# A change to a kernel

A Trainium2 kernel in Tile. Each change is traced through the code before it is run; then its result is given, and at the end why.

## The inputs

From the reference program:

~~~python
D_MODEL = 1024
BATCH = 1
SEQ = 2048
DEPTH = 1
D_MIX = D_MODEL
ATT_HEADS = 8
HEAD_DIM = 64
D_ATT = ATT_HEADS * HEAD_DIM
D_CONV = D_MIX - D_ATT
DILATED_PATTERNS = ((128, 1), (512, 4), (2048, 16))
ROPE_THETA = 500000.0
ROT_DIM = HEAD_DIM // 4
CONV_WIDTH = 31
N_MEM = 256
XATT_HEADS = 4
XATT_HEAD_DIM = D_MODEL // XATT_HEADS
D_FF = 4 * D_MODEL
D_IN = 3 * D_ATT + 2 * D_CONV
EPS = 1e-6
NEG_INF = -1e30
kernel_name = "hybrid_dilated_swa_conformer_encoder"
_drawn_inputs = setup_inputs
def setup_inputs(seed: int = 0) -> dict:
    key = jax.random.key(seed)
    ks = jax.random.split(key, 20)
    f32 = jnp.float32
    def w(k, shape, fan_in):
        return jax.random.normal(k, shape, f32) * (fan_in ** -0.5)
    def gain(k, shape):
        return 1.0 + 0.02 * jax.random.normal(k, shape, f32)
    return {
        "x": jax.random.normal(ks[0], (BATCH, SEQ, D_MODEL), f32),
        "mem": jax.random.normal(ks[1], (BATCH, N_MEM, D_MODEL), f32),
        "norm_mix_g": gain(ks[2], (DEPTH, D_MODEL)),
        "w_in": w(ks[3], (DEPTH, D_MODEL, D_IN), D_MODEL),
        "conv_w": w(ks[4], (DEPTH, CONV_WIDTH, D_CONV), CONV_WIDTH),
        "conv_b": 0.02 * jax.random.normal(ks[5], (DEPTH, D_CONV), f32),
        "conv_ln_g": gain(ks[6], (DEPTH, D_CONV)),
        "conv_ln_b": 0.02 * jax.random.normal(ks[7], (DEPTH, D_CONV), f32),
        "w_out": w(ks[8], (DEPTH, D_MIX, D_MODEL), D_MIX),
        "norm_x_g": gain(ks[9], (DEPTH, D_MODEL)),
        "norm_mem_g": gain(ks[10], (DEPTH, D_MODEL)),
        "w_xq": w(ks[11], (DEPTH, D_MODEL, D_MODEL), D_MODEL),
        "w_xk": w(ks[12], (DEPTH, D_MODEL, D_MODEL), D_MODEL),
        "w_xv": w(ks[13], (DEPTH, D_MODEL, D_MODEL), D_MODEL),
        "w_xo": w(ks[14], (DEPTH, D_MODEL, D_MODEL), D_MODEL),
        "norm_mlp_g": gain(ks[15], (DEPTH, D_MODEL)),
        "w_up": w(ks[16], (DEPTH, D_MODEL, D_FF), D_MODEL),
        "w_down": w(ks[17], (DEPTH, D_FF, D_MODEL), D_FF),
        "norm_final_g": gain(ks[18], (D_MODEL,)),
    }
def setup_inputs(seed=0):
    import zlib
    import numpy as np
    out = dict(_drawn_inputs(seed))
    spreads = {}
    factors = {'norm_mix_g': 5.658,
     'conv_b': 3.518,
     'conv_ln_g': 5.356,
     'conv_ln_b': 6.51,
     'norm_x_g': 8.0,
     'norm_mem_g': 8.0,
     'norm_mlp_g': 9.89,
     'norm_final_g': 8.463}
    for name, (base, spread) in spreads.items():
        noise = np.random.default_rng([zlib.crc32(name.encode()), seed]).standard_normal(out[name].shape)
        drawn = base * np.exp(spread * noise) if base else spread * noise
        out[name] = __import__('jax').numpy.asarray(drawn.astype(out[name].dtype))
    for name, factor in factors.items():
        out[name] = (out[name] * factor).astype(out[name].dtype)
    return out
~~~

## The kernel

This version passes the check below. Parts that the changes do not touch are left out, as marked.

~~~python
import math
from contextlib import ExitStack
from itertools import chain, islice
import numpy as np
import concourse.bass as bass
from concourse import mybir
from concourse.masks import make_identity
F32 = mybir.dt.float32
F32R = mybir.dt.float32r
F16 = mybir.dt.float16
BF16 = mybir.dt.bfloat16
I32 = mybir.dt.int32
# ... lines 13 to 17 left out
P = 128
S = 2048
D = 1024
H = 8
HD = 64
# ... lines 23 to 30 left out
KC = D // P
NG = S // 512
# ... lines 33 to 40 left out
def hybrid_layer(ctx, tc, A, out):
    nc = tc.nc
    ACT, DVE, POOL, PE = nc.scalar, nc.vector, nc.gpsimd, nc.tensor
    def pool(name, space=None, stack=ctx, side="left"):
        kw = {"reuse_waits": "tile", "side": side} if space is None else {"space": space}
        return stack.enter_context(tc.tile_pool(name=name, bufs=1, **kw))
# ... lines 47 to 49 left out
    top = pool("top", side="right")
    top.tile([P, 256], F32, name="tpad")
    cst = pool("cst")
    psp = pool("psp", PSUM)
    banks = {"mm": (0, 1, 2), "a": (3, 4), "b": (5, 6), "c": (7,), "mem": "b"}
    turn = {}
    def ps(kind, name, shape=(P, 512), dtype=F32):
        if isinstance(banks[kind], str):
            kind = banks[kind]
        n = turn.get(kind, 0)
        turn[kind] = n + 1
        return psp.tile(list(shape), dtype, tag=f"bank{banks[kind][n % len(banks[kind])]}", name=name)
    last = {}
    def after(stack, *names):
        for nm in names:
            if nm in last:
                stack.enter_context(tc.issue_after(last[nm].ins))
    def pinned(gen, *names):
        while True:
            with ExitStack() as st:
                after(st, *names)
                if next(gen, st) is st:
                    return
            yield
    def weave(main, *sides):
        due = [0.0] * len(sides)
        for _ in main:
            for i, (side, rate) in enumerate(sides):
                due[i] += rate
                while due[i] >= 1:
                    due[i] -= 1
                    next(side, None)
    def drain(*gens):
        for g in gens:
            for _ in g:
                pass
# ... lines 86 to 97 left out
    ust = [[dr.tile([P, 2 * 1024], F16, name=f"ust{fg}_{i}") for i in range(7)] for fg in range(10)]
# ... lines 99 to 129 left out
    def setup0():
        mvec = t2("mvec", F32, (8, P))
# ... lines 132 to 135 left out
    def setup():
        vecs, cwn = t2("vecs", F32, (64, P)), t2("cwn", F32, (32, DCONV))
        DVE.memset(vecs, 0.0)
        DVE.memset(cwn, 0.0)
        for nm, key in (("norm_mix_g", "mix"), ("norm_x_g", "x"), ("norm_mlp_g", "mlp"),
                        ("conv_b", "conv_b"), ("conv_ln_g", "ln_g"), ("conv_ln_b", "ln_b")):
            v = A[nm][0].rearrange("(k p) -> k p", p=P)
# ... lines 143 to 155 left out
    def gmax2(dst, cols):
        q = lp.tile([P, 8], F32, tag="nsq", name="gsq")
        m = lp.tile([P, 4], F32, tag="nsm", name="gsm")
        for i, c in enumerate(cols):
            DVE.tensor_tensor(q[:, 0:c.shape[1]], c, c, op=ALU.mult)
            DVE.tensor_reduce(m[:, i:i + 1], q[:, 0:c.shape[1]], axis=AX.X, op=ALU.max)
# ... lines 162 to 164 left out
        DVE.tensor_reduce(dst, pc[:, 0:n * P].rearrange("p (n m) -> p n m", n=n), axis=AX.X, op=ALU.max)
    p2n = [0]
    def pow2(mul, inv, ss, target, *names, of=None):
        with ExitStack() as st:
# ... lines 169 to 172 left out
            n = mul.shape[1]
            p2n[0] ^= 1
            v = p2s[:, 16 * p2n[0]:16 * p2n[0] + 16]
            DVE.tensor_scalar(v[:, 0:n], of, 1e-30, None, op0=ALU.max)
            POOL.tensor_tensor(v[:, 4:4 + n], v[:, 0:n], mhalf.to_broadcast([P, n]), op=ALU.pow)
            DVE.tensor_scalar(v[:, 8:8 + n], v[:, 4:4 + n], target, None, op0=ALU.mult)
            DVE.tensor_scalar(mul.bitcast(I32), v[:, 8:8 + n].bitcast(I32), 0x7F800000, None, op0=ALU.bitwise_and)
            DVE.reciprocal(inv, mul)
    def bcol(i):
        return bd[:, i:i + 1]
    S_UP, S_DN, S_OUT, S_A, S_B = (bcol(i) for i in range(5))
    I_UP, I_DN, I_OUT, I_A, I_B = (bcol(8 + i) for i in range(5))
    TC, TX, TM = (bcol(16 + i) for i in range(3))
    ITC, ITX, ITM = (bcol(20 + i) for i in range(3))
    K_OUT, K_A, K_B, K_UP, K_DN = (bcol(24 + i) for i in range(5))
# ... lines 188 to 194 stand in the diff
            ACT.activation(q, t, AF.Square, accum_out=acc2[:, i:i + 1])
        gens = [one(wcols(w_up, P * i), 8, i) for i in range(32)]
        gens += [one(wcols(w_out, 0, 1024, rows=(i, i + 1)), 1, 32 + i) for i in range(8)]
        gens += [one(w_down[P * i:P * i + P, :].unsqueeze(1), 1, 76 + i) for i in range(32)]
        yield from loads_ahead(gens, 2)
    def loads_ahead(gens, n=1):
        for g in gens[:n]:
            next(g)
        for i, g in enumerate(gens):
            if i + n < len(gens):
                next(gens[i + n])
            yield
            next(g, None)
    def sums_of(dst, spans, op):
        pc = ps("c", "sums")
        lo, hi = spans[0][0], spans[-1][1]
        PE.matmul(pc[:, 0:hi - lo], onesq, acc2[:, lo:hi], start=True, stop=True)
        for i, (a, b) in enumerate(spans):
            DVE.tensor_reduce(dst[i], pc[:, a - lo:b - lo], axis=AX.X, op=op[i])
    def bounds():
# ... lines 215 to 252 left out
        with ExitStack() as st:
            after(st, "dve")
            TS(v[:, 0:1], c[19], 1e-30, None, op0=ALU.max)
            POOL.tensor_tensor(v[:, 1:2], v[:, 0:1], mhalf, op=ALU.pow)
# ... lines 257 to 270 left out
    def side_scale():
        c = bd[:, 59:60]
        with ExitStack() as st:
            after(st, "pe", "dve")
            pc = ps("c", "asum")
            n = AS[1] - AS[0]
            PE.matmul(pc[:, 0:n], onesq, acc2[:, AS[0]:AS[1]], start=True, stop=True)
            DVE.tensor_reduce(c, pc[:, 0:n], axis=AX.X, op=ALU.add)
            DVE.tensor_scalar(c, c, 4.0, None, op0=ALU.mult)
        yield
        pow2(S_A, I_A, None, 32768.0, "dve", of=c)
        yield
# ... lines 283 to 310 left out
    def newton_rsqrt(dst, v, t):
        POOL.tensor_tensor(dst, v, mhalf.to_broadcast([P, v.shape[1]]), op=ALU.pow)
# ... lines 313 to 318 left out
    def wsplit2(wp, raw, name, scale, shape=(P, 8, P)):
# ... lines 320 to 336 left out
    def conv_load(c, n, alloc):
        u = alloc("u", (P, 542), f"cu{c}_{n}")
        dma(u, uscr[c][:, 512 * n:512 * n + 542])
        return u
    def conv_unit(c, n, alloc, u, kept=None):
        acc = alloc("acc" if kept is None else f"cs{c}", (P, 512), f"cacc{c}_{n}")
# ... lines 343 to 347 left out
        if kept is None:
            dma(cscr[c][:, 512 * n:512 * (n + 1)], acc)
        else:
            kept.append(acc)
        yield
    def conv_ln(n, alloc, cs=None):
# ... lines 354 to 356 left out
        for c in range(4 if load else 0):
            t = alloc(f"cs{c}", F32, f"lc{n}_{c}")
            dma(t, cscr[c][:, sl])
            cs.append(t)
        sm = alloc("sum", F32, f"lsum{n}")
        q = alloc("q", F32, f"lq{n}")
        col = [alloc(f"col{i}", F32, f"lcol{n}{i}", (P, 4)) for i in range(3)]
# ... lines 364 to 397 left out
        for c in range(4):
            if n:
                ht = (cs[c - 1] if c else alloc("hi", F32, f"lhl{n}")).bitcast(F16)
                th_, tl_ = ht[:, 0:512], ht[:, 512:1024]
            else:
                th_, tl_ = [cats[0][x, 4 + c] for x in "hl"]
            if n:
                ACT.activation(th_, cs[c], AF.Copy, scale=TC)
                DVE.scalar_tensor_tensor(tl_, cs[c], TC, th_, op0=ALU.mult, op1=ALU.subtract)
            else:
                POOL.tensor_scalar(cs[c], cs[c], TC, None, op0=ALU.mult)
                ACT.copy(th_, cs[c])
                POOL.tensor_tensor(tl_, cs[c], th_, op=ALU.subtract)
            for t, d in zip((th_, tl_), (cath, catl)) if n else ():
                dma(d[4 + c][:, sl], t)
            yield
    def flat(t):
        return t.rearrange("p h a b -> p (h a b)")
    ready = set()
    def prep(fgs, q, alloc):
# ... lines 418 to 423 stand in the diff
            late.clear()
        def hi(o, i):
            ACT.activation(o, i, AF.Copy, scale=S_UP if fg < 8 else S_A)
        def lo(o, i, h):
            DVE.scalar_tensor_tensor(o, i, S_UP if fg < 8 else S_A, h, op0=ALU.mult, op1=ALU.subtract)
        for fg in fgs:
            for j in range(2):
                nm = f"{fg}{j}"
                raw = [alloc(f"ch{i}", (P, 8, P), F32, f"pw{i}_{nm}") for i in range(2)]
                step()
                for i in range(2):
                    if fg < 8:
                        dma(raw[i], wcols(w_up, (4 * fg + 2 * i + j) * P), q)
                    else:
                        v = ascr[fg - 8].rearrange("p (h j k) n -> p h j k n", h=2, j=2)
                        dma(raw[i].rearrange("p (h k c) m -> p h k (c m)", h=2, k=2),
                            v[:, :, j, :, 256 * i:256 * i + 256], q)
                a11, a12, a21, a22 = (r[:, 4 * i:4 * i + 4] for r in raw for i in range(2))
# ... lines 442 to 456 stand in the diff
                yield
                step()
                DVE.tensor_tensor(a12, a12, a11, op=ALU.subtract)
                lo(t2[:, 1], raw[1], t2[:, 0])
# ... lines 461 to 477 stand in the diff
            ready.add(fg)
        step()
    early = ExitStack()
    wp = pool("weights")
    mems = ExitStack()
    xna = {3: pool("x3", stack=lin)}
    lp = pool("lin", stack=lin)
    lp.tile([P, 496], F32, name="lpad")
    xna.update({n: pool(f"x{n}", stack=early, side="right") for n in (0, 1)})
    wqk = pool("wqk", stack=early, side="right")
    mrw = pool("memraw", stack=mems, side="right")
    XH_ = {}
    XL_ = {}
    def xpool(part, i, n, name, shape=(P, 2, 512), dtype=F32R):
        return xna[n].tile(list(shape), dtype, tag=f"x{part}{i}", name=name)
# ... lines 493 to 515 left out
    def rstd_nat(sp, nat, name):
# ... lines 517 to 522 left out
        if name[0] == "x":
            DVE.tensor_reduce(acc2[:, 72 + int(name[1]):73 + int(name[1])], ss[:, 0:n], axis=AX.X, op=ALU.add)
# ... lines 525 to 528 left out
    def xprep(sp, ns):
        nat = xload(sp, ns[0])
        yield
        for n in ns:
# ... lines 533 to 541 left out
            for k in range(KC):
# ... lines 543 to 551 left out
                POOL.tensor_tensor(XL_[k, n], xv, XH_[k, n], op=ALU.subtract)
                yield
            nat = nxt
    def t2(name, dtype=F32, shape=(P, 512)):
        return lp.tile(list(shape), dtype, tag="t2", name=name, bufs=8)
    def memory(sp):
# ... lines 558 to 580 left out
        def wtiles(name, shape=(P, 8, P)):
            i = cnt[0] % 4
            cnt[0] += 1
            raw = (wp if i < 2 else mrw).tile(list(shape), F32, tag="raw", name=f"mraw_{name}", bufs=3 if i < 2 else 2)
            return [raw] + [wqk.tile(list(shape), F32R, tag=f"q{2 * i + e}", name=f"mw{e}_{name}") for e in range(2)]
        def split(src, name, shape=(P, 8, P)):
            raw, hi, lo = wtiles(name, shape)
            dma(raw, src)
            ACT.copy(hi, raw)
            DVE.tensor_tensor(lo, raw, f(hi), op=ALU.subtract)
            return hi, lo
# ... lines 592 to 622 left out
        for h in range(XH):
            wt, wts = wts, []
            for k2 in range(4):
# ... lines 626 to 632 left out
                ev = t2(f"ea{h}{k2}")
# ... lines 634 to 649 left out
        for h in range(XH):
            wt, wts = wts, []
            for mc in range(2):
                for nh in range(2):
# ... lines 654 to 660 left out
                    ev = t2(f"eb{h}{mc}{nh}")
# ... lines 662 to 673 left out
    def linear(wh, wl, n):
        pt = ps("mm", "lin")
        drain(linear_steps(pt, wh, wl, n))
        return pt
    def linear_steps(pt, wh, wl, n):
        for k in range(KC):
            a, b = (wh[k], wl[k]) if isinstance(wh, list) else (wh[:, k, :], wl[:, k, :])
# ... lines 681 to 683 left out
    def pipeline(*units, done):
# ... lines 685 to 687 left out
        for i, n in enumerate((4, 3, 1)):
            go(i, n - done[i] if i < 2 else n)
# ... lines 690 to 697 left out
    def glu(c, ns, fine=False):
        sig = {}
        def unit(x, c0):
            again = (x, c) in tiles_scaled
            if not again:
                raw = wp.tile([P, 8, P], F32, tag="raw", name=f"raw_{x}{c}{ns[0]}", bufs=3)
# ... lines 704 to 706 left out
                w = wp.tile([P, 2, 8, P], F16, tag="raw", name=f"wr_{x}{c}{ns[0]}", bufs=3)
# ... lines 708 to 717 left out
            for n in ns:
# ... lines 719 to 722 left out
                if x == "g":
                    sig[n] = t2(f"sig{c}_{n}")
                    last["act"] = ACT.activation(sig[n], pt, AF.Tanh, scale=wcol((x, c), 2))
                else:
                    u = t2(f"u{c}_{n}")
# ... lines 728 to 731 left out
    def vscale():
        for pr in range(4):
            sq = [t2(f"vsq{pr}{q}", F32, (P, 4, P)) for q in range(2)]
# ... lines 735 to 741 left out
            with ExitStack() as st:
# ... lines 743 to 748 left out
                POOL.tensor_tensor(v[:, 1:2], v[:, 0:1], mhalf, op=ALU.pow)
# ... lines 750 to 755 left out
    def lin_v(g, ns, again=False, fine=False):
        raws = []
        for e in range(0 if again else 2):
            raws.append(wp.tile([P, 8, P], F32, tag="raw", name=f"raw_v{g}{e}", bufs=3))
# ... lines 760 to 769 left out
        for e, raw in enumerate(raws):
# ... lines 771 to 777 left out
            POOL.tensor_tensor(wl[:, :, es], raw, wh[:, :, es], op=ALU.subtract)
        if not again and ns[-1] < NG - 1:
            dma(vscr, wv)
        yield
        for t in range(4 * ns[0], 4 * ns[-1] + 4):
# ... lines 783 to 790 left out
            POOL.memset(st[:, :, HD:HD + 2], 1.0)
# ... lines 792 to 800 left out
    def qk_load():
        v = w_in.rearrange("(k p) m -> p k m", p=P)
        def one(i, isq, kk):
            base = 0 if isq else DATT
            raw = wqk.tile([P, 2, 512], F32, tag=f"q{i}", name=f"qkw{i}")
# ... lines 806 to 815 left out
        with ExitStack() as st:
# ... lines 817 to 819 left out
            DVE.tensor_reduce(v[:, 0:2], pc[:, 0:8].rearrange("p (a b) -> p a b", a=2), axis=AX.X, op=ALU.add)
# ... lines 821 to 835 left out
    def lin_qk(isq, c):
        nm = f"{'q' if isq else 'k'}{c}"
# ... lines 838 to 841 left out
        if c == 0:
            for kk in range(4):
                t = (wqk if isq else lbk).tile([P, 2, 2, 512], F16, tag=f"q{kk}", name=f"qks{nm}{kk}")
# ... lines 845 to 848 left out
            for n in range(0 if isq else NG):
# ... lines 850 to 853 left out
        hi, lo = ([qkw[isq, k // 2][:, e, k % 2][:, P * c:P * c + P] for k in range(KC)]
# ... lines 855 to 859 left out
        if not isq:
            far = [lbk.tile([P, 16, 160], F16, tag=f"st{x}", name=f"st{x}_{nm}") for x in "hl"]
            for t in far:
                POOL.memset(t[:, :, 0:PADI], 0.0)
                POOL.memset(t[:, :, PADI + P:], 0.0)
        ev = qks[:, 14 + z:15 + z]
        for n in range(NG):
            pt = linear(hi, lo, n)
            if c == 0:
                ct, sw = t2(f"ct_{nm}{n}"), t2(f"sw_{nm}{n}")
# ... lines 870 to 872 left out
                POOL.tensor_tensor(sw, sw, ropes[n, 1], op=ALU.mult)
                POOL.tensor_tensor(ct, ct, sw, op=ALU.add)
# ... lines 875 to 877 left out
            if isq:
                o = lbk.tile([P, 512], F16, tag="qh", name=f"qh_{nm}{n}", bufs=3)
                l = lbk.tile([P, 512], F16, tag="ql", name=f"ql_{nm}{n}", bufs=3)
# ... lines 881 to 890 left out
            if n == NG - 1:
# ... lines 892 to 894 left out
    def ln_tiles(pl):
        def alloc(role, dtype, name, shape=(P, 512)):
            if role[:3] == "col":
                return pl.tile(list(shape), F32, tag="cl_" + role, name=name)
            return pl.tile(list(shape), dtype, tag="u", name=name, bufs=2)
        return alloc
    def conv_units(pl, n, cs=(0, 1, 2, 3), ahead=True, kept=None):
        def alloc(role, shape, name):
            return pl.tile(list(shape), F32, tag=role, name=name, bufs=1 if role[:2] == "cs" else 2)
        u = conv_load(cs[0], n, alloc)
        yield
        yield
        for i, c in enumerate(cs):
            nxt = conv_load(cs[i + 1], n, alloc) if ahead and i + 1 < len(cs) else None
            yield from conv_unit(c, n, alloc, u, kept)
            u = nxt or (conv_load(cs[i + 1], n, alloc) if i + 1 < len(cs) else None)
    def conv(pl, n):
        cs = []
        yield from pinned(conv_units(pl, n, kept=cs), "dve")
        yield from pinned(conv_ln(n, ln_tiles(pl), cs), "pe", "act", "dve")
    def both(*gens):
        for _ in zip(*gens):
            yield
        drain(*gens)
    def edges():
        zrow = wp.tile([64, 1, VR], F16, tag="raw", name="zrow", bufs=3)
        DVE.memset(zrow, 0.0)
        zb = zrow.to_broadcast([64, 4, VR])
        for t0 in (0, 256 + S):
            dma(vtok[:, t0:t0 + 256].rearrange("r (q x) e -> q r (x e)", q=64), zb)
# ... lines 925 to 927 left out
    with ExitStack() as st:
        sp = pool("stage", stack=st)
# ... lines 930 to 935 left out
        alln = tuple(range(NG))
        early01 = (0, 1)
        weave(islice(mg, 12), (xp, 0.34))
        weave(islice(mg, 23), (xp, 0.65))
# ... lines 940 to 946 left out
            yield
            next(units[1])
            yield
        weave(mg, (xp, 0.65), (lead(), 0.5))
        drain(xp)
        banks["mm"] = (0, 1, 2, 5, 6)
        steps = pipeline(*units, *glu(3, early01), lin_v(0, alln), lin_v(1, early01), done=(3, 2))
        qkl = qk_load()
        next(steps)
        later = xprep(sp, (2, 3))
        weave(islice(steps, 9), (later, 2.2), (qkl, 1.2))
        drain(later, qkl)
    mems.close()
    mems.close()
# ... lines 961 to 988 stand in the diff
    mask = pool("mask", side="right").tile([P, 6 * 256 + P], F32, name="mask")
    dma(mask, A["masks"])
    wk = pool("att_work", side="right")
    wk.tile([P, 144], F32, name="wpad")
    def att_probs(pat, m, so, dst, mn):
        nk = dst.shape[1]
        last["dve"] = DVE.tensor_tensor_reduce(dst, so, mask[:, 256 * m:256 * m + nk], SCORE, 3e38, ALU.add, ALU.min, mn)
        last["act"] = ACT.activation(dst, dst, AF.Exp, bias=mn, scale=-1.0)
    def att_turn(sm):
        pt = ps("T", "pt", (P, 4, P))
        for j in range(4):
            last["pe"] = PE.transpose(pt[:, j, :], sm[:, j, :], ident)
        ph = wk.tile([P, 4, P], F16, tag="ph", name="ph", bufs=3)
        pl = wk.tile([P, 4, P], F16, tag="pl", name="pl", bufs=3)
# ... lines 1003 to 1009 left out
    def low_parts(pl, n, bufs, tag):
        t = [pl.tile([P, n], F16, tag=f"{tag}{i}", name=f"{tag}{i}") for i in range(bufs)]
        for x in t:
            POOL.memset(x[64:P], 0.0)
# ... lines 1014 to 1052 left out
    def att_far(p2_, h, k, vt, q, done):
        pr, hh = divmod(h, 2)
        o8 = {}
        def unit(rq):
# ... lines 1057 to 1077 left out
            if rq % 2:
                dma(ofar[pr][hh].rearrange("(p r) e -> p r e", r=16)[:, 4 * rq - 4:4 * rq + 4], o2, POOL)
            if rq == 3:
                done()
# ... lines 1082 to 1084 left out
    def load_sum(p, pr):
        ld = aq.tile([P, 2, 4, 2, ROW], F32, tag="ld", name=f"ld{p}{pr}")
        ts = slice(512 * p, 512 * (p + 1))
        q = POOL if p > 1 else None
# ... lines 1089 to 1093 left out
    def combine(p, pr, o0):
# ... lines 1095 to 1106 left out
        e3 = top.tile([P, 3, 4, 2], F32, tag="ce", name=f"ce{p}{pr}")
        mm_ = sm_[:, 0].rearrange("p (j h) -> p j h", h=2)
        W = DVE if p > 1 or pr == H // 2 - 1 else POOL
# ... lines 1110 to 1113 left out
        W.tensor_tensor(e3[:, 0], mm_, o0[:, :, :, HD + 1], op=ALU.subtract)
        W.tensor_tensor(e3[:, 1:3], mm_.unsqueeze(1).to_broadcast([P, 2, 4, 2]), ld[:, :, :, :, HD + 1],
                        op=ALU.subtract)
        yield
        with ExitStack() as st:
            after(st, "act")
            ACT.activation(e3, e3, AF.Exp)
        d3 = sm_[:, 1:4].rearrange("p q (j h) -> p q j h", h=2)
        W.tensor_tensor(d3[:, 0], e3[:, 0], o0[:, :, :, HD], op=ALU.mult)
        W.tensor_tensor(d3[:, 1:3], e3[:, 1:3], ld[:, :, :, :, HD], op=ALU.mult)
# ... lines 1124 to 1131 left out
        W.tensor_tensor(e3, e3, d2.unsqueeze(1).to_broadcast([P, 3, 4, 2]), op=ALU.mult)
        at = aq.tile([P, 4, 2, HD], F32, tag="cat", name=f"cat{p}{pr}")
        parts = [ld[:, i, :, :, 0:HD] for i in range(2)]
        for i, x in ((2, parts[1]), (0, o0[:, :, :, 0:HD]), (1, parts[0])):
            (POOL if i == 2 and p < 1 else W).tensor_tensor(x if i else at, x, e3[:, i].unsqueeze(3).to_broadcast([P, 4, 2, HD]),
                                                  op=ALU.mult)
        for x in parts:
            W.tensor_tensor(at, at, x, op=ALU.add)
# ... lines 1140 to 1142 left out
        with ExitStack() as st:
            after(st, "pe", "act", "dve")
            pt = ps("T", f"catT{p}{pr}")
            for j in range(4):
                PE.transpose(pt[:, j * P:(j + 1) * P], at[:, j].rearrange("p h d -> p (h d)"), ident)
# ... lines 1148 to 1153 left out
    def att_units(p, far, then):
        keys = q3 = None
        if far:
            keys, q3 = far_keys(far, 0), far_q(0)
# ... lines 1158 to 1160 left out
        def load_v(pr, pats):
            q = POOL if p == 1 and pr == 0 else None
# ... lines 1163 to 1165 left out
            if 0 in pats:
                vt[0] = aq.tile([P, 5, 2 * VW], F16, tag="v1", name=f"v1_{p}{pr}")
                for c in range(5):
                    t0 = 256 + 512 * p + P * c - 64
                    dma(vt[0][:, c], vtok[pr][t0:t0 + P].rearrange("(i r) e -> r i e", r=16), q)
# ... lines 1171 to 1175 left out
        def unit(pr, hh, pat, g, k, q_, opt, o0):
# ... lines 1177 to 1185 left out
            for z in range(2):
# ... lines 1187 to 1191 left out
                else:
                    qs = slice(blk, 512, 4)
                    kv = k[:, blk:16:4, 0:64].rearrange("p r (c i) -> p c r i", c=2)
                    m = 3 if p == 0 else (5 if p == NG - 1 else 4)
# ... lines 1196 to 1216 left out
            if g and hh and pat:
                if not far:
                    POOL.tensor_copy(os_[:, :, :, HD + 1], lows)
                dma(oscr[pr][512 * p:512 * (p + 1)].rearrange("(p b) e -> p b e", b=4),
                    os_.rearrange("p b h e -> p b (h e)"),
                    nc.scalar if not far else (nc.sync if pr == H // 2 - 1 else POOL))
# ... lines 1223 to 1233 left out
        for pr in range(H // 2):
            o0 = aq.tile([P, 4, 2, ROW], F32, tag="o0", name=f"o0_{p}{pr}", bufs=2)
            tail = []
            for hh in range(2):
                h = 2 * pr + hh
                if far:
                    k, q_ = keys, q3
                    if h < H - 1:
                        keys, q3 = far_keys(far, h + 1), far_q(h + 1)
# ... lines 1243 to 1256 left out
    def att(p, far=None):
        comb = iter(())
        def then(pr, o0):
            nonlocal comb
            drain(comb)
# ... lines 1262 to 1265 left out
        for i, u in enumerate(chain(att_units(p, far, then), (None,) * 2)):
# ... lines 1267 to 1286 left out
        pl, tag, bufs = (wp, "ws", 2) if i < 2 else (wq, "ws", 2) if i < 4 else (wp, "raw", 3)
        return pl.tile([P, 2, *shape[1:]], F16, tag=tag, name=f"ws_{name}", bufs=bufs)
    unsaved = []
    def save(n):
        while len(unsaved) > n:
            key, t = unsaved.pop(0)
            with ExitStack() as st:
                after(st, "load")
                dma(wst[key], flat(t))
    def wpost(src, name, scale, shape=(P, 8, P), key=None, p=0):
        if p and key is not None:
            save(0)
            t = wtile(name, 7, shape)
            dma(flat(t), wst[key])
            return two(t)
        raw = wp.tile(list(shape), F32, tag="raw", name=f"raw_{name}", bufs=3)
# ... lines 1303 to 1311 left out
        raw = wp.tile([P, 8, P], F32, tag="raw", name=f"raw_o0{m}", bufs=3)
# ... lines 1313 to 1320 left out
    ct0 = pool("cat0", side="right")
# ... lines 1322 to 1327 left out
    with ExitStack() as st:
        p2_ = pool("att_far", stack=st, side="right")
# ... lines 1330 to 1332 left out
        lbv = pool("far_v", stack=st)
        rest = pinned(pipeline(*frest[:2], lin_v(1, (2, 3), True, True), *frest[2:], ahead(0), ahead(1), done=(2, 2)), "pe")
# ... lines 1335 to 1337 left out
        def ln_alloc(role, dtype, name, shape=(P, 512)):
            if role[:3] == "col":
                return top.tile(list(shape), F32, tag="cl_" + role, name=name)
# ... lines 1341 to 1344 left out
            if role in ("cs2", "cs3", "sum"):
                return aq.tile(list(shape), F32, tag={"cs2": "cth", "cs3": "ctl", "sum": "cat"}[role], name=name)
            return t2(name, dtype)
        ln0 = pinned(conv_ln(0, ln_alloc), "pe", "dve")
        first = pinned(att(0, p2_), "pe")
        weave(islice(first, 50), (ln0, 0.33), (rest, 1.0))
        drain(ln0)
        weave(islice(first, 74), (rest, 1.0))
        drain(rest)
    lin.close()
    banks.update(mm=(0, 1, 2), ux=(0,), uy=(1,), uz=(2,), T=(5, 6), O=(7,))
    wq = pool("w_post", side="right")
# ... lines 1357 to 1362 left out
    def tmp(name, bufs=5, dtype=F32, shape=(P, 512)):
        return pp.tile(list(shape), dtype, tag="tmp", name=name, bufs=bufs)
    def xquad(q, j, name):
        return xp_.tile([P, 4, 512], F16, tag=f"x{q}{j}", name=name)
    def ytile(q, k, name, dtype=F16):
        return yp.tile([P, 512], dtype, tag=f"y{q}{k}", name=name)
# ... lines 1369 to 1393 left out
    def load_pair(p, half, j):
        for q, src in (("h", cath), ("l", catl)):
            for e in range(2):
                k = 4 * (1 - half) + 2 * j + e
                dma(cats[p][q, k], src[k][:, 512 * p:512 * (p + 1)], POOL)
    def resid_linear(load, rhs, korder, resid, hs, ssum, scale, gains, y, name, steps=False, wide=False,
                     put=None):
        for ms in ((0, 1, 2, 3) if wide else (0, 1, 2), () if wide else (3,), (4,), (5,), (6,), (7,)):
# ... lines 1402 to 1404 left out
            for ks in [korder[a:b] for a, b in zip(cuts, cuts[1:])] if len(ms) > 1 else (korder,):
                for m, (wh, wl) in zip(ms, wt):
# ... lines 1407 to 1410 left out
                    if steps and ks[-1] != korder[-1]:
# ... lines 1412 to 1423 left out
    def pass_tile(tag, shape, dtype, name):
        return (ct0 if tag[0] == "c" else sw).tile(list(shape), dtype, tag=tag, name=name)
# ... lines 1426 to 1429 left out
    def columns(p, side):
        names = {"B11": 0, "T1": 1, "T4": 2}
        if p == 1 and not side:
            names["B12"] = 7
        one = {(n, q): yp.tile([P, 4, 256], F16, tag=f"y{q}{i}", name=f"{n}{q}{p}{side}") for n, i in names.items() for q in "hl"}
        two_ = {(n, q): [yp.tile([P, 2, 2, 256], F16, tag=f"y{q}{i + x}", name=f"{n}{q}{p}{x}{side}") for x in range(2)]
                for n, i in (("B2", 3), ("T32", 5)) for q in "hl"}
        src = {n: (lambda q, k, n=n: one[n, q][:, k]) for n in names}
        for n, m, z in (("B21", "B2", 0), ("B22", "B2", 1), ("T3", "T32", 0), ("T2", "T32", 1)):
# ... lines 1439 to 1442 left out
    def put_columns(one, two_, hs, pos, neg):
        def put(m, h, g):
            k = m % 4
            if m < 4:
                t = tmp("t1")[:, 0:256]
                DVE.tensor_tensor(t, h[:, 256:512], h[:, 0:256], op=ALU.subtract)
                for n, x in (("B11", h[:, 0:256]), ("T1", t), ("B12", h[:, 256:512])):
# ... lines 1450 to 1463 left out
            a, b = (one["T4", q][:, k] for q in "hl")
# ... lines 1465 to 1473 left out
    def quad(p, fg, src, sink, rsb):
        def tile(i):
            t = wtile(f"t{p}{fg}{i}", 7, (P, 8, P))
            dma(flat(t), ust[fg][i])
            return t
        def pair(i):
            a = [tile(i + j) for j in range(2)]
            return [[[t[:, e, 4 * x:4 * x + 4] for e in range(2)] for t in a] for x in range(2)]
        def prod(pt, w, n, more=False):
            for j in range(2):
                for k in range(4):
                    mm3(halved(pt)[:, j], w[j][0][:, k], w[j][1][:, k], src[n]("h", k), src[n]("l", k),
                        not (more or k or j), k == 3, bool(more or j))
        def kept(pt, n):
            e = tmp(f"{n}{p}{fg}")
            last["act"] = ACT.copy(e, pt)
            return e
        def done(e, pt, i, z):
            DVE.tensor_tensor(e, e, pt, op=ALU.add)
            e3 = halved(e)
            last["dve"] = DVE.scalar_tensor_tensor(e3, e3, 0.0, rsb[:, 256 * z:256 * z + 256].unsqueeze(1).to_broadcast([P, 2, 256]),
                                                   op0=ALU.max, op1=ALU.mult)
            ACT.activation(e, e, AF.Square)
            sink(e, i, z)
        X, Y, Z = (ps(f"{'q' if p == NG - 1 else 'u'}{x}", "up") for x in "xyz")
        w11, w12 = pair(0)
        prod(X, w11, "B11")
        e1 = kept(X, "e1")
        prod(Y, w12, "B21")
        yield
        w2, w1 = pair(2)
        done(e1, Y, 0, 0)
        prod(X, w2, "T2", True)
        e2 = kept(X, "e2")
        prod(Z, w1, "T1")
        e4 = kept(Z, "e4")
        yield
        w3, w22 = pair(4)
        prod(X, w3, "T3", True)
        e3 = kept(X, "e3")
        done(e4, X, 1, 1)
        Y = ps("qy" if p == NG - 1 else "uy", "up")
        prod(Y, w22, "T4")
        yield
        t = tile(6)
        done(e3, Y, 1, 0)
        prod(Z, [[t[:, e, 4 * j:4 * j + 4] for e in range(2)] for j in range(2)], "B22", True)
        done(e2, Z, 0, 1)
        yield
    def post(p):
# ... lines 1524 to 1532 left out
        mlp = last_mlp(hs, env) if p == NG - 1 else None
# ... lines 1534 to 1536 left out
        if p:
            one, two_, side = columns(p, "s")
# ... lines 1539 to 1549 left out
        def soft(sp_, t):
# ... lines 1551 to 1553 left out
            DVE.tensor_reduce(mx, sp_.rearrange("p (z m) -> p z m", z=2), axis=AX.X, op=ALU.min)
# ... lines 1555 to 1570 left out
        def soft_block(e, z):
            mx = top.tile([P, 2], F32, tag="xmx", name="xmx", bufs=3)
            dn = top.tile([P, 2], F32, tag="xdn", name="xdn", bufs=3)
            DVE.tensor_reduce(mx, halved(e), axis=AX.X, op=ALU.min)
# ... lines 1575 to 1592 left out
        def side_quad(hp, pth, ptl):
            def tile(i):
                t = wtile(f"s{p}{hp}{i}", 7, (P, 8, P))
                dma(flat(t), ust[8 + hp][i])
                return t
            def pair(i):
                a = [tile(i + j) for j in range(2)]
                return [[[t[:, e, 4 * x:4 * x + 4] for e in range(2)] for t in a] for x in range(2)]
            def prod(pt, w, n, more=False):
                for t in range(2):
                    ts_ = slice(P * t, P * t + P)
                    for k in range(4):
                        wh, wl = (x.rearrange("p (k c) m -> p k (c m)", k=2)[:, k % 2] for x in w[k // 2])
                        mm3(halved(pt)[:, t], side[n]("h", k)[:, ts_], side[n]("l", k)[:, ts_], wh, wl,
                            not (more or k or t), k == 3, bool(more or t))
            def kept(pt, n):
                e = tmp(f"s{n}{p}{hp}")
                last["act"] = ACT.copy(e, pt)
                return e
            def done(e, pt, i, z):
                last["dve"] = DVE.tensor_tensor(e, e, pt, op=ALU.add)
                soft_block(e, z)
                late.append((pth, ptl, i, z, e))
# ... lines 1616 to 1651 stand in the diff
        for hp in range(XH // 2):
            pth, ptl = (xquad(q, hp, f"pt{q}{p}{hp}") for q in "hl")
            for e in range(4):
                pr_["h", 4 * hp + e], pr_["l", 4 * hp + e] = pth[:, e], ptl[:, e]
            if p:
                for _ in side_quad(hp, pth, ptl):
                    if mlp and hp:
                        next(mlp)
                    yield
                continue
            sps = []
            for kk in range(4):
                ah, al = wpost(ascr[hp, :, 2 * kk:2 * kk + 2, :], f"a{p}{hp}{kk}", S_A, (P, 2, 512))
                for t in range(4):
                    if kk == 0:
                        sps.append(ps("xs", "xs"))
# ... lines 1668 to 1685 left out
        xl = resid_linear(lambda m: wpost(bscr[m], f"b{p}{m}", S_B), pr_, list(range(KC)), lambda m: hs[m], hs, ssum, K_B,
# ... lines 1687 to 1692 left out
        order = orders.get(p)
# ... lines 1694 to 1713 left out
        held = None if p else []
# ... lines 1715 to 1718 left out
        if p == NG - 1:
            yield from mlp
            return
        for g in range(FG // 2):
# ... lines 1723 to 1765 left out
            if end:
                drain(prepping.get(p, ()))
# ... lines 1768 to 1803 left out
    def last_mlp(hs, env):
        FG, p = 8, NG - 1
# ... lines 1806 to 1848 left out
        def steps_ahead(fg, b, ws):
            def sub(o, x, y_):
                return lambda: DVE.tensor_tensor(b[o], b[x], b[y_], op=ALU.subtract)
            def piece(n, w):
                def go():
                    t = ct0.tile([P, 2, 2, 512], F16, tag=("ch0", "ch1", "cl0", "cl1")[n % 4], name=f"ws_d{p}{fg}_{n}")
# ... lines 1855 to 1859 left out
        def seven(fg, ws, more_):
            half = {"A11": A1, "S3": S3, "S4": S4, "A12": A12, "A22": A22, "S2": S2, "S1": S1}
            at = {k: (lambda x, j, t, k=k: half[k][x][:, j, P * t:P * t + P]) for k in half}
            X, Y, Z = ([ps(kind, "dn") for _ in range(2)] for kind in ("ux", "uy", "uy"))
            for n, (key, pts, more, t0, c0) in enumerate((
                    ("A11", X, False, 0, 0), ("A12", Y, False, 0, 0), ("S2", X, True, 0, 1), ("S1", Z, False, 2, 1),
                    ("S3", X, True, 2, 1), ("S4", Z, True, 0, 1), ("A22", X, True, 2, 0))):
                wh, wl = ws[n]
                for t in range(2):
                    for j in range(2):
                        mm3(pts[t], at[key](0, j, t), at[key](1, j, t), wh[:, j], wl[:, j], not more and j == 0, j == 1,
                            more)
                    a = row(t0 + t)[:, 512 * c0:512 * c0 + 512]
# ... lines 1873 to 1875 left out
        def plain(fg, todo):
            ws = [wpost(wcols(w_down, m * 256, 256, (4 * fg, 4 * fg + 4)), f"d{p}{fg}_{m}", S_DN, (P, 4, 256),
                        32 + 4 * fg + m, p) for m in range(4)]
            for t in range(4):
                for c in range(2):
                    pt = ps("tr", "dn")
                    for h in range(2):
                        wh, wl = ws[2 * c + h]
                        for k in range(4):
                            mm3(halved(pt)[:, h], *(x[:, k, P * t:P * t + P] for x in q1), wh[:, k], wl[:, k],
# ... lines 1886 to 1904 left out
        q1 = [xquad(q, 1, f"hq{q}") for q in "hl"]
        z1 = [[zp.tile([P, 512], F16, tag=f"z{3 * i + n}", name=f"hz{i}{n}") for n in range(3)] for i in range(2)]
        A1, S3 = ([halved(x[:, n]) for x in q1] for n in range(2))
        A2 = [x[:, 2:4] for x in q1]
# ... lines 1909 to 1918 left out
        for fg in range(FG - 1):
# ... lines 1920 to 1924 left out
            else:
                gen = quad(p, fg + 1, env["src"], into(q1), rsb)
            next(gen)
            if fg % 2:
                drain(plain(fg, todo))
# ... lines 1930 to 1948 left out
    for p in range(NG):
        main = post(p)
        if p == 0:
            banks.update(S=(3,), m3=(4,))
            main_ = pinned(main, "pe")
            weave(islice(main_, 4), (first, 2))
            weave(islice(main_, 8), (first, 0.5))
            drain(first)
        sides = []
        if p + 1 < NG:
            cg = conv(cv, p + 1)
            sides = [(att(p + 1), 0.95)]
            prepping[p] = pinned(prep(preps.get(p, ()), POOL if p else None, pass_tile), "dve", "act")
            weave(islice(main, 23 if p else 29), *sides)
            sides.append((cg, 0.85 if p else 1.0))
            weave(islice(main, 4 if p else 27), *sides)
            sides.append((prepping[p], 1.2 if p else 0.9))
        weave(main, *sides)
        drain(*(g for g, _ in sides))
def _constants():
# ... lines 1969 to 1973 left out
    t1 = (128 * c - 64 + 16 * i + r).reshape(-1)[None, :]
    c, a, i = np.meshgrid(np.arange(2), np.arange(4), np.arange(32), indexing="ij")
    t2 = (4 * (32 * c - 16 + i) + a).reshape(-1)[None, :]
    out = []
    for t in (t1, t2):
# ... lines 1979 to 1982 left out
    freqs = np.float32(500000.0) ** (-np.arange(0, 16, 2, dtype=np.float32) / np.float32(16))
    ang = np.arange(S, dtype=np.float32)[:, None] * freqs.astype(np.float32)[None, :]
# ... lines 1985 to 1987 left out
    rope = np.stack([cos[j], sg * sin[j]]).astype(np.float32)
# ... lines 1989 to 1992 left out
def kernel(**inputs):
# ... lines 1994 to 2002 left out
    for name, a in src.items():
        a = _np.ascontiguousarray(a)
        arrays[f"in_{name}_dram"] = a
        args[name] = nc.dram_tensor(f"in_{name}_dram", a.shape, _mybir.dt.from_np(a.dtype), kind="ExternalInput").ap()
    outs = []
    for i, (shape, dtype) in enumerate(_OUTS):
        dt = _mybir.dt.from_np(_np.dtype(dtype))
# ... lines 2010 to 2015 left out
~~~

## The check

Each version is built for the chip and then run in the instruction-level simulator with its race detector on. The run must end, and the outputs must be finite and agree with the reference within bounds. A version can fail by a data race, a semaphore race, a deadlock, NaN or inf, wrong values, a read of memory that it has not written, or a refusal by the build. The simulator fills memory that was never written with NaN and refuses most reads of bytes that still belong to an earlier tile. Tile gives a tile its slot at its first write; tiles of one tag take their slots in the order in which the code first writes them, while other ready work may be reordered; a deadlock over slots is found when the kernel is built. The race detector takes semaphore waits and drains, with what follows from them, as order. Queue order serves between TensorE's matmuls and transposes, except in the row-tile case below; on another engine it does not order a compute instruction's write after an earlier compute instruction's read, whatever the distance. It also counts as data races, when nothing orders them, two engines on one PSUM bank and 32-partition quadrant, reads included; two matmuls from different row tiles of one tiling mode into one bank and quadrant; and two Pool instructions in which different Q7 cores both read or both write the same 16 partitions, the cores being counted from each operand's start partition. A wait on an engine's compute instruction covers its earlier compute instructions. Most reads of SBUF or PSUM bytes last written under another tensor's name are refused, padding included.

## Change 1, to the kernel above

~~~diff
--- before.py
+++ after.py
@@ -188,7 +188,7 @@
     UPS, OUTS, AS, BS, XS, DNS = (0, 32), (32, 40), (40, 56), (56, 72), (72, 76), (76, 108)
     def scan():
         def one(src, shape, i):
-            t = wqk.tile([P, 1024], F32, tag=f"q{4 + i % 4}", name=f"scan{i}")
+            t = wqk.tile([P, 1024], F32, tag=f"q{5 + i % 3}", name=f"scan{i}")
             q = lp.tile([P, 1024], BF16, tag="wjunk", name=f"sjunk{i}")
             dma(t.rearrange("p (a b) -> p a b", a=shape), src)
             yield
@@ -418,6 +418,14 @@
         late = []
         def give(d, t):
             late.append((d, t))
+        def both(name):
+            t = alloc("cl0", (P, 2, 8, P), F16, name)
+            return t if isinstance(t, list) else (t[:, 0], t[:, 1], t)
+        def give_both(d, t):
+            if len(t) == 3:
+                return give(d, flat(t[2]))
+            for e in range(2):
+                give(d.rearrange("p (e k m) -> p e k m", e=2, k=8)[:, e], t[e])
         def step():
             for d, t in late:
                 dma(d, t, q)
@@ -442,15 +450,15 @@
                 yield
                 yield
                 step()
-                t0 = alloc("cl0", (P, 2, 8, P), F16, f"pt0_{nm}")
-                hi(t0[:, 0], raw[0])
+                t0 = both(f"pt0_{nm}")
+                hi(t0[0], raw[0])
                 s1 = alloc("s1", (P, 4, P), F32, f"ps1_{nm}")
                 DVE.tensor_tensor(s1, a21, a22, op=ALU.add)
                 DVE.tensor_tensor(a21, a11, a21, op=ALU.subtract)
                 yield
                 step()
-                lo(t0[:, 1], raw[0], t0[:, 0])
-                give(ust[fg][j], flat(t0))
+                lo(t0[1], raw[0], t0[0])
+                give_both(ust[fg][j], t0)
                 DVE.tensor_tensor(a11, s1, a11, op=ALU.subtract)
                 t2 = alloc("cl1", (P, 2, 8, P), F16, f"pt2_{nm}")
                 hi(t2[:, 0], raw[1])
@@ -461,17 +469,17 @@
                 give(ust[fg][4 + j], flat(t2))
                 yield
                 step()
-                t1 = alloc("cl0", (P, 2, 8, P), F16, f"pt1_{nm}")
-                hi(t1[:, 0, 0:4], a11)
-                hi(t1[:, 0, 4:8], s1)
+                t1 = both(f"pt1_{nm}")
+                hi(t1[0][:, 0:4], a11)
+                hi(t1[0][:, 4:8], s1)
                 t3 = alloc("s4", (P, 2, 4, P), F16, f"pt3_{nm}")
                 hi(t3[:, 0], a12)
                 yield
                 step()
-                lo(t1[:, 1, 0:4], a11, t1[:, 0, 0:4])
-                lo(t1[:, 1, 4:8], s1, t1[:, 0, 4:8])
+                lo(t1[1][:, 0:4], a11, t1[0][:, 0:4])
+                lo(t1[1][:, 4:8], s1, t1[0][:, 4:8])
                 lo(t3[:, 1], a12, t3[:, 0])
-                give(ust[fg][2 + j], flat(t1))
+                give_both(ust[fg][2 + j], t1)
                 give(ust[fg][6].rearrange("p (e j c) -> p e j c", e=2, j=2)[:, :, j], t3.rearrange("p e a b -> p e (a b)"))
                 yield
             step()
@@ -961,28 +969,31 @@
     edges()
     vsc = vscale()
     def side_tile(tag, shape, dtype, name):
-        at = {"ch0": "q0", "ch1": "q1", "cl0": "q2", "cl1": "q3"}.get(tag)
-        return wqk.tile(list(shape), dtype, tag=at, name=name) if at else t2(name, dtype, shape)
-    side = pinned(chain(side_scale(), prep((8, 9), POOL, side_tile)), "dve", "act")
+        if tag == "cl0":
+            return [t2(f"{name}{e}", dtype, (P, 8, P)) for e in range(2)]
+        if tag == "cl1":
+            return wqk.tile(list(shape), dtype, tag="q4", name=name)
+        return sd.tile(list(shape), dtype, tag=tag, name=name) if tag[0] == "c" else t2(name, dtype, shape)
+    side = pinned(chain(side_scale(), prep((8, 9), None, side_tile)), "dve", "act")
     scn = pinned(chain(scan(), bounds()), "pe", "act")
     with ExitStack() as st:
         cu = pool("conv0", stack=st)
         conv0 = pinned(conv_units(cu, 0, ahead=False), "dve")
         with ExitStack() as st2:
             lbk = pool("lin_k", stack=st2)
+            sd = pool("side", stack=st2)
             weave(islice(steps, 2), (vsc, 0.4))
-            weave(islice(steps, 10), (vsc, 0.4), (conv0, 0.78), (scn, 1.6))
-            weave(islice(steps, 22), (vsc, 0.4), (conv0, 0.78), (scn, 1.6), (side, 1.9))
-            drain(vsc)
+            weave(islice(steps, 32), (vsc, 0.4), (conv0, 0.78), (scn, 1.6), (side, 1))
+            drain(vsc, side)
             next(steps)
         lbv = pool("lin_v", stack=st)
-        weave(islice(steps, 3), (scn, 2), (side, 1.9))
-        weave(islice(steps, 5), (conv0, 1.05), (scn, 2), (side, 1.9))
+        weave(islice(steps, 3), (scn, 2))
+        weave(islice(steps, 5), (conv0, 1.05), (scn, 2))
         frest = [u for c in range(4) for u in glu(c, (2, 3), True)]
         for u in frest[:2] * 2:
             next(u)
-        weave(steps, (conv0, 1.05), (scn, 2), (side, 3))
-        drain(conv0, scn, side)
+        weave(steps, (conv0, 1.05), (scn, 2))
+        drain(conv0, scn)
     early.close()
     kq = pool("att_keys", side="right")
     aq = pool("att_q", side="right")
@@ -1616,36 +1627,68 @@
             def turn():
                 if len(late) > 1:
                     turn_block(*late.pop(0))
-            b = [(0, 1, 2, 3), (1, 0, 2, 3)][hp]
-            X, Y, Z = (ps(f"s{i}", "xs") for i in b[:3])
-            w11, w12 = pair(0)
-            prod(X, w11, "B11")
-            e1 = kept(X, "e1")
-            w2, w1 = pair(2)
-            prod(Z, w1, "T1")
-            e4 = kept(Z, "e4")
-            turn()
-            yield
-            prod(Y, w12, "B21")
-            done(e1, Y, 0, 0)
-            t = tile(6)
-            prod(X, w2, "T2", True)
-            turn()
-            e2 = kept(X, "e2")
-            yield
-            prod(Z, [[t[:, e, 4 * j:4 * j + 4] for e in range(2)] for j in range(2)], "B22", True)
-            done(e2, Z, 0, 1)
-            turn()
-            w3, w22 = pair(4)
-            yield
-            prod(X, w3, "T3", True)
-            done(e4, X, 1, 1)
-            turn()
-            e3 = kept(X, "e3")
-            Y = ps(f"s{b[3]}", "xs")
-            prod(Y, w22, "T4")
-            done(e3, Y, 1, 0)
-            yield
+            if p < NG - 1:
+                b = [(0, 1, 2, 3), (1, 0, 3, 2)][hp]
+                X, Y, Z = (ps(f"s{i}", "xs") for i in b[:3])
+                w11, w12 = pair(0)
+                prod(X, w11, "B11")
+                e1 = kept(X, "e1")
+                prod(Y, w12, "B21")
+                turn()
+                yield
+                w2, w1 = pair(2)
+                done(e1, Y, 0, 0)
+                prod(X, w2, "T2", True)
+                turn()
+                e2 = kept(X, "e2")
+                prod(Z, w1, "T1")
+                e4 = kept(Z, "e4")
+                yield
+                w3, w22 = pair(4)
+                prod(X, w3, "T3", True)
+                done(e4, X, 1, 1)
+                turn()
+                e3 = kept(X, "e3")
+                Y = ps(f"s{b[3]}", "xs")
+                prod(Y, w22, "T4")
+                yield
+                t = tile(6)
+                done(e3, Y, 1, 0)
+                turn()
+                prod(Z, [[t[:, e, 4 * j:4 * j + 4] for e in range(2)] for j in range(2)], "B22", True)
+                done(e2, Z, 0, 1)
+                yield
+            else:
+                b = [(0, 1, 2, 3), (1, 0, 2, 3)][hp]
+                X, Y, Z = (ps(f"s{i}", "xs") for i in b[:3])
+                w11, w12 = pair(0)
+                prod(X, w11, "B11")
+                e1 = kept(X, "e1")
+                w2, w1 = pair(2)
+                prod(Z, w1, "T1")
+                e4 = kept(Z, "e4")
+                turn()
+                yield
+                prod(Y, w12, "B21")
+                done(e1, Y, 0, 0)
+                t = tile(6)
+                prod(X, w2, "T2", True)
+                turn()
+                e2 = kept(X, "e2")
+                yield
+                prod(Z, [[t[:, e, 4 * j:4 * j + 4] for e in range(2)] for j in range(2)], "B22", True)
+                done(e2, Z, 0, 1)
+                turn()
+                w3, w22 = pair(4)
+                yield
+                prod(X, w3, "T3", True)
+                done(e4, X, 1, 1)
+                turn()
+                e3 = kept(X, "e3")
+                Y = ps(f"s{b[3]}", "xs")
+                prod(Y, w22, "T4")
+                done(e3, Y, 1, 0)
+                yield
         turn_late = turn_block if p else turn_probs
         banks.update({f"s{i}": (i,) for i in range(4)})
         banks.update(xs=(0, 1, 2, 3), S=(4,))
~~~

### Trace

Step 1. The diff, hunk by hunk.
- `scan`: tag `q{4 + i % 4}` becomes `q{5 + i % 3}`, in pool `wqk`.
- `prep`: new local `both` and `give_both`; `t0` and `t1` become pairs of halves, a list of two tiles or two views of one tile.
- `side_tile`: `cl0` becomes two `t2` tiles, `cl1` is `wqk` tag `q4`, `ch0`/`ch1` go to new pool `sd`, and the prep queue changes from `POOL` to `None`.
- Weave: `sd` opens in `st2`, `side` starts after 2 steps at rate 1 and is drained inside `st2`.
- `side_quad`: for `p < NG - 1` a new product order and bank tuple `(1, 0, 3, 2)` for `hp` 1; for the last `p` the old text.

Step 2. Does `scan` with three slots still hold its loads? `loads_ahead(gens, 2)` loads i=0 (q5) and i=1 (q6). Trip 0 loads i=2 (q7), yields, then runs the Square of 0. Trip 1 loads i=3 into q5, whose reader, Square 0, is already in the code. A middle trip i=36 loads 38 (q7), whose previous holder 35 was squared one trip before. At i=70 and i=71 no further load is made. At most three tiles are live on three tags, so no reader of an old tile depends on the new tile.

Step 3. Are the `prep` halves right in both forms? From `pass_tile`, `both` returns `(t[:, 0], t[:, 1], t)`, each half `(P, 8, P)`. `hi(t1[0][:, 0:4], a11)` then writes `(P, 4, P)`, the same bytes as the old `t1[:, 0, 0:4]`. `len(t) == 3`, so `give_both` sends `flat(t[2])`, as before.

From `side_tile` the list has two tiles. `d.rearrange("p (e k m) -> p e k m", e=2, k=8)[:, e]` on a `[P, 2048]` tile gives `[P, 8, 128]` at element offset 1024e. That is the layout `flat` gave. Both DMAs together name all 2048 columns once. Dim 0 stays the partition, as the Trainium skill requires of an SBUF DMA pattern.

Step 4. Are all elements written before those DMAs? `hi(t0[0])` and `lo(t0[1])` cover 8 blocks each. `t1[0]` gets 0:4 and 4:8, and so does `t1[1]`, before `give_both` runs. The DMA is traced at the next `step()`. The local `both` hides the outer generator helper only inside `prep`, which does not call the outer one. The local `t2` of `prep` does not reach `side_tile`, whose `t2` is the enclosing function. Nothing is read unwritten here.

Step 5. Sizes. `t2(f"{name}{e}", F16, (P, 8, P))` is 1024 × 2 = 2048 bytes, equal to `(P, 512)` F32. `cl1` is 2 × 1024 × 2 = 4096 bytes, equal to a scan tile. `ch0` and `ch1` are 4096 bytes each, so `sd` adds 8192 bytes on the left while `lbk` is open. `lbv` opens only after `st2` closes. Several pools have left-out tiles, so the total cannot be formed; the growth stays an open risk.

Step 6. Does `sd` outlive its use? `drain(vsc, side)` stands in the inner `with`, before it closes. `side` has 2 yields from `side_scale` plus 2 × 2 × 6 = 24 from `prep`, 26 in all, and 32 steps at rate 1 exhaust it anyway. The `step()` after the last `j` trip in `prep` emits the last DMAs before the generator ends. The later `drain(conv0, scn)` rightly omits `side`.

Step 7. Are the inputs of `side` ready ten steps earlier? `side_scale` reads `acc2[:, AS[0]:AS[1]]`, and the side loads read `ascr`. The memory generator `mg` is run to its end by `weave(mg, (xp, 0.65), (lead(), 0.5))`, before `side` exists, so their producers come earlier in the code. `S_A` is made by `pow2` before `prep` begins, through `chain`. `scan` writes columns 0–40 and 76–108 of `acc2`, disjoint from 40–56.

Step 8. Could `t2`, with 8 slots, deadlock? Per `(fg, j)` the first writes run `pt0_0`, `s1`, `pt0_1`, `pt1_0`, `t3`, `pt1_1`. The write of `pt1_1` needs a slot while `s1`, `pt1_0` and `t3` are held for it. `pt0` has its DMA traced earlier and needs nothing later. That holds three. `vscale` takes two a trip, and `lin_qk` takes `ct` and `sw` at `c == 0`, two more. Three plus four plus the one wanted is eight, so the printed lines show no cycle. The margin is small, since left-out lines may take more.

Step 9. Could `q4` hang? `cl1` has a single slot. `pt2_81` needs the DMA of `pt2_80`, given one stage after its write and traced at the following `step()`. The earlier holder is a q/k weight tile `qkw{i}`, whose readers are in partly left-out lines. The old `scan` also took `q4` from step 2. If a weight held it late, `lo(t2[:, 1], raw[1], ...)` would stall, and `ch1` with it. No printed line shows a main instruction that needs the side to advance before that weight is read. This rests on unseen lines and is not taken as a fault.

Step 10. Is the `side_quad` algebra kept? X takes B11 (`e1`), then T2 accumulates (`e2`), then T3 accumulates (`e3`). Y is B21, and `done(e1, Y)` gives B11+B21. Z starts with T1 (`e4`), and `done(e4, X)` follows T3 in both versions: previously X also held B11+T2+T3 there. The second Y is T4 for `done(e3, Y)`. Z adds B22 with `more=True`, and `done(e2, Z)` reads T1+B22. Each pair and its `i, z` equal the old ones. `e4` is copied before B22 is added.

Step 11. PSUM banks. `hp` 0 uses X=0, Y=1, Z=2, Y'=3. `hp` 1 uses X=1, Y=0, Z=3, Y'=2. Bank 1 was last read by `done(e1)`, bank 0 by `kept(X, "e3")`, bank 3 by `done(e3)` and bank 2 by `done(e2)`, all traced before the new tiles' first writes. Each accumulator has its bank alone, so a `first_mm` in Y does not clear the bits of X or Z, by the Trainium skill's PSUM page.

Step 12. Weight and `tmp` slots. `pair(0)` takes two of three `raw` slots, and both B11 and B21 are issued before `pair(2)`. `pair(4)` follows T2 and T1, and `tile(6)` adds one. No weight's last reader is placed after a need for its slot. `late` reaches 2 after `done(e4)`, and `turn` pops `e1`; after `done(e3)` it pops `e4`; `hp` 0 ends with 2 entries, as before. At most four `e` tiles are live of five. `hp` 1 also ends with 2. The four yields per call are unchanged, so `islice` counts hold.

Step 13. Weighing. No printed line gives a race, wrong value or unwritten read. The remaining risks are the unseen space total for the 8192 bytes of `sd`, then a slot cycle over `t2` or `q4`. The riskiest new access is the split pair in `t2` sent by two DMAs, closed by the `give_both` rearrange and by `step()` following both `lo` writes. The forecast is a pass.

Verdict before the run: it passes the check (chance of passing: 72 in 100).

### Result

The version passed the check.

## Why change 1 passed

A near version deadlocked:

~~~text
DeadlockException: Deadlock detected!
Tile raw_v01_4159 (needed by I-4160, InstDMACopy from kernel.py::48) is waiting for a slot of tag 'raw' of pool 'weights' (bufs=3); all of that tag's slots are held by raw_a30_3966, raw_g30_3771, raw_v00_4157.
Tile pw0_80_2947 (needed by I-2949, InstDMACopy from kernel.py::48) is waiting for a slot of tag 'q0' of pool 'wqk' (bufs=1); all of that tag's slots are held by qksq00_2781.
Tile pw1_80_2948 (needed by I-2950, InstDMACopy from kernel.py::48) is waiting for a slot of tag 'q1' of pool 'wqk' (bufs=1); all of that tag's slots are held by qksq01_2786.
[cut]
~~~

From that version to this one (the hunks that bear on the fault; 4 others are left out):

~~~diff
--- before.py
+++ after.py
@@ -189,5 +189,5 @@
     def scan():
         def one(src, shape, i):
-            t = wqk.tile([P, 1024], F32, tag=f"q{4 + i % 4}", name=f"scan{i}")
+            t = wqk.tile([P, 1024], F32, tag=f"q{5 + i % 3}", name=f"scan{i}")
             q = lp.tile([P, 1024], BF16, tag="wjunk", name=f"sjunk{i}")
             dma(t.rearrange("p (a b) -> p a b", a=shape), src)
@@ -962,6 +970,9 @@
     vsc = vscale()
     def side_tile(tag, shape, dtype, name):
-        at = {"ch0": "q0", "ch1": "q1", "cl0": "q2", "cl1": "q3"}.get(tag)
-        return wqk.tile(list(shape), dtype, tag=at, name=name) if at else t2(name, dtype, shape)
+        if tag == "cl0":
+            return [t2(f"{name}{e}", dtype, (P, 8, P)) for e in range(2)]
+        if tag == "cl1":
+            return wqk.tile(list(shape), dtype, tag="q4", name=name)
+        return sd.tile(list(shape), dtype, tag=tag, name=name) if tag[0] == "c" else t2(name, dtype, shape)
     side = pinned(chain(side_scale(), prep((8, 9), None, side_tile)), "dve", "act")
     scn = pinned(chain(scan(), bounds()), "pe", "act")
@@ -971,16 +982,17 @@
         with ExitStack() as st2:
             lbk = pool("lin_k", stack=st2)
+            sd = pool("side", stack=st2)
             weave(islice(steps, 2), (vsc, 0.4))
             weave(islice(steps, 32), (vsc, 0.4), (conv0, 0.78), (scn, 1.6), (side, 1))
-            drain(vsc)
+            drain(vsc, side)
             next(steps)
         lbv = pool("lin_v", stack=st)
-        weave(islice(steps, 3), (scn, 2), (side, 1))
-        weave(islice(steps, 5), (conv0, 1.05), (scn, 2), (side, 1))
+        weave(islice(steps, 3), (scn, 2))
+        weave(islice(steps, 5), (conv0, 1.05), (scn, 2))
         frest = [u for c in range(4) for u in glu(c, (2, 3), True)]
         for u in frest[:2] * 2:
             next(u)
-        weave(steps, (conv0, 1.05), (scn, 2), (side, 3))
-        drain(conv0, scn, side)
+        weave(steps, (conv0, 1.05), (scn, 2))
+        drain(conv0, scn)
     early.close()
     kq = pool("att_keys", side="right")
~~~

The easiest place to break was an early side chain that needs slots the main chain still holds. `lin_qk` puts the q halves on `wqk` tags `q{kk}`, kk 0 to 3, when `isq` holds. A one-slot tag passes on only after the holder's last reader, and the tag's later tile waits.

The near version let the side begin after 2 steps but still mapped `ch0` and `ch1` to `q0` and `q1`. Its message names this pair: `pw0_80_2947` waits for `q0`, held by `qksq00_2781`, and `pw1_80_2948` for `q1`, held by `qksq01_2786`. The rest of the cycle is cut. Likely the main chain, which must finish reading those halves, stood behind side work through the slot order of the shared tag `t2`, with `raw_v01_4159` stuck behind it.

Here `return sd.tile(list(shape), dtype, tag=tag, name=name) if tag[0] == "c"` gives the raw loads their own slots. `cl0` goes to `t2`, `cl1` to `q4`, and `q{5 + i % 3}` takes the scan off `q4`. No side tile remains on `q0` to `q3`. `drain(vsc, side)` ends the side before `sd` closes. In the original kernel, likely the start after 12 steps protected the old tags. The rule comes from the message and the stated slot order.

On a chip. No chip run of this version is shown, and a pass in the simulator leaves that open.

The trace in hindsight. The forecast was right, but the deciding risk was only half reached. Steps 8 and 9 asked about slot cycles on `t2` and `q4`; no step noted that leaving `q0` to `q3` frees the side from the q halves that `lin_qk` holds.

Step 6 is false: "2 × 2 × 6 = 24 from `prep`, 26 in all". Each `(fg, j)` trip has 7 yields, so `prep` gives 28 and the side 30. Its conclusion stands, since 32 calls at rate 1 still exhaust it.

Step 5 left the space total open, and steps 8 and 9 rested on left-out lines; the pass settles space and the slot cycles in this build. The `side_quad` order of steps 10 to 12 passes too.

To carry over. When a side chain is moved earlier beside a main chain, list every one-slot tag it writes and check who holds that tag at the new time, and whether that holder's last reader can run without the side chain.
